# A change to a kernel

A Trainium2 kernel in raw Bass. Each change is traced through the code before it is run; then its result is given, and at the end why.

## The inputs

From the reference program:

~~~python
D_MODEL = 1024
BATCH = 1
SEQ = 256
DEPTH = 2
MLA_HEADS = 6
MLA_Q_RANK = 384
MLA_KV_RANK = 256
MLA_NOPE = 64
MLA_ROPE = 32
MLA_QK = MLA_NOPE + MLA_ROPE
MLA_V = 64
DIFF_HEADS = 4
DIFF_QK = 64
DIFF_V = 2 * DIFF_QK
GQA_HEADS = 6
GQA_KV_HEADS = 2
GQA_GROUP = GQA_HEADS // GQA_KV_HEADS
GQA_DIM = 64
GRID_W = 64
Q_BLOCK = 128
ROPE_THETA = 10000.0
EPS = 1e-6
FFN_HIDDEN = -(-(8 * D_MODEL) // (3 * 256)) * 256
IN_SIZES = [
    MLA_Q_RANK, MLA_KV_RANK, MLA_ROPE,
    DIFF_HEADS * 2 * DIFF_QK, DIFF_HEADS * 2 * DIFF_QK, DIFF_HEADS * DIFF_V,
    GQA_HEADS * GQA_DIM, GQA_KV_HEADS * GQA_DIM, GQA_KV_HEADS * GQA_DIM,
]
IN_WIDTH = sum(IN_SIZES)
IN_OFFSETS = [int(v) for v in np.cumsum(IN_SIZES)[:-1]]
MIX_WIDTH = MLA_HEADS * MLA_V + DIFF_HEADS * DIFF_V + GQA_HEADS * GQA_DIM
HEAD_DIM = 64
NA_HEADS = 8
NA_WIDTH = NA_HEADS * HEAD_DIM
NA_KH_MAX = 8
NA_KW = 16
NA_QCOLS = 16
NA_KCOLS = NA_QCOLS + NA_KW
SW_HEADS = 8
SW_KV_HEADS = 2
SW_WINDOW = 128
def setup_inputs(seed=0):
    out = dict(first_inputs(seed))
    for name, value in second_inputs(seed + 1).items():
        if name != "x":
            out[name + "_2"] = value
    return out
def setup_inputs(seed=0):
    import zlib
    import numpy as np
    out = dict(_drawn_inputs(seed))
    spreads = {}
    factors = {'mla_q_norm': 8.0,
     'mla_kv_norm': 8.0,
     'mla_q_gain': 8.0,
     'mla_k_gain': 8.0,
     'diff_q_gain': 4.109,
     'diff_k_gain': 3.832,
     'diff_out_gain': 4.325,
     'gqa_q_gain': 8.0,
     'gqa_k_gain': 8.0,
     'ffn_norm': 3.022,
     'emb_ln_g_2': 7.748,
     'emb_ln_b_2': 7.743,
     'b_gate_2': 34.288,
     'na_rpb_2': 8.0,
     'sw_sink_2': 64.0}
    for name, (base, spread) in spreads.items():
        noise = np.random.default_rng([zlib.crc32(name.encode()), seed]).standard_normal(out[name].shape)
        drawn = base * np.exp(spread * noise) if base else spread * noise
        out[name] = __import__('jax').numpy.asarray(drawn.astype(out[name].dtype))
    for name, factor in factors.items():
        out[name] = (out[name] * factor).astype(out[name].dtype)
    return out
~~~

## The kernel

This version passes the check below. Parts that the changes do not touch are left out, as marked.

~~~python
import math
from contextlib import ExitStack
import numpy as np
import concourse.bass as bass
from concourse import mybir
F32 = mybir.dt.float32
F32R = mybir.dt.float32r
I32 = mybir.dt.int32
U32 = mybir.dt.uint32
ALU = mybir.AluOpType
ACT = mybir.ActivationFunctionType
AX = mybir.AxisListType
P = 128
S = 256
TB = S // P
# ... lines 16 to 23 left out
MH, MQR, MKVR, MNOPE, MROPE, MV = 6, 384, 256, 64, 32, 64
MQK = MNOPE + MROPE
DH, DQ = 4, 64
DV = 2 * DQ
GH, GKV, GD = 6, 2, 64
# ... lines 29 to 37 left out
MIX = MH * MV + DH * DV + GH * GD
O_ORDER = [3, 4, 5, 6, 0, 1, 2, 7, 8, 9]
# ... lines 40 to 74 left out
H_GROUPED = sum(halves_of(w) for _, w in chunks_in1()[5:])
# ... lines 76 to 86 left out
def stream_order():
    order = list(range(TOTAL))
    late = sum(halves_of(w) for _, w in chunks_in1()[4:])
    for l in range(LAYERS):
# ... lines 91 to 94 left out
        order[b:b + H_O] = [b + k for k in O_ORDER]
# ... lines 96 to 104 left out
A_KV = A_QA + TB * MH * MQK
A_KA = A_KV + TB * MH * (MNOPE + MV)
A_MLA = A_KA + TB * MH * MQK
A_T3 = A_MLA + TB * MH * (MQK + MROPE)
A_END = A_T3
N_QK1 = 2 * DH + GH // GKV + 1
N_QK = N_QK1 + 2 * MH - 2 * DH
# ... lines 112 to 118 left out
N_MAP1 = 2 * DH + GH + MH
# ... lines 120 to 129 left out
ROPEW = 2 * (MQK + DQ + GD)
F_MQ, F_MK, F_DQ, F_DK, F_GQ, F_GK = 0, MQK, 2 * MQK, 2 * MQK + DQ, 2 * MQK + 2 * DQ, 2 * MQK + 2 * DQ + GD
R_G, R_GS, R_OG, R_LAM = 0, ROPEW, 2 * ROPEW, 2 * ROPEW + DV
# ... lines 133 to 146 left out
POOL_BEFORE = [sum(p < n for p in POOL_LO) for n in range(TOTAL + 1)]
class Count:
    def __init__(self):
        self.base, self.n, self.saved = 0, 0, []
    def at(self, d=0):
        return self.base + (self.n + d)
    def enter(self, i, per):
        self.saved.append((self.base, self.n, per))
        self.base = self.base + (i * per + self.n)
        self.n = 0
    def leave(self, trips):
        base, n, per = self.saved.pop()
        assert self.n == per, (self.n, per)
        self.base, self.n = base, n + trips * per
# ... lines 161 to 163 left out
class Stream:
    def __init__(self):
        self.s, self.periods = 0, 0
    def half(self, d=0):
        s = self.s + d
        return s, self.periods
    def done(self, d=0):
        return self.periods * PERIOD + (self.s + d + 1)
def build(nc, A):
    ctx = ExitStack()
    with ctx:
        def sb(name, shape, dt=F32):
            return ctx.enter_context(nc.sbuf_tensor(name, shape, dt))
        def sem(name):
            return ctx.enter_context(nc.semaphore(name))
# ... lines 179 to 182 left out
        KX = MIX // P
        x_hi = sb("x_hi", [P, KX, S], F32R)
        x_lo = sb("x_lo", [P, KX, S], F32R)
        O = sb("O", [P, TB, MIX])
# ... lines 187 to 192 left out
        PP = sb("PP", [P, 4, TB, S])
        PT = sb("PT", [P, 2, TB, S])
# ... lines 195 to 202 left out
        bank = [ctx.enter_context(nc.psum_tensor(f"bank{i}", [P, 512], F32)) for i in range(8)]
        XS = O[:, :, 0:D]
# ... lines 205 to 222 left out
        x_sets = [(x_hi, x_lo), (qk_l[:, 0:KD, :], qk_l[:, KD:2 * KD, :])]
# ... lines 224 to 228 left out
        BG = PP[:, 0:2, :, :].rearrange("p b t n -> p (b t n)")
        BG2 = PT[:, :, :, :].rearrange("p b t n -> p (b t n)")
        t1, t2 = BG, BG2
        sc_mla = arena[:, A_MLA:A_T3]
        hT_hi, hT_lo = x_hi[:, KD:KD + 2, :], x_lo[:, KD:KD + 2, :]
        at = [0]
# ... lines 235 to 241 left out
        negm, psum_, rsum, esink = sm(16), sm(16), sm(16), sm(8)
# ... lines 243 to 297 left out
        p_ready = sem("p_ready")
# ... lines 299 to 301 left out
        o_full = sem("o_full")
        o_done = sem("o_done")
# ... lines 304 to 307 left out
        bc_full, bc_done = sem("bc_full"), sem("bc_done")
        na_gated = sem("na_gated")
        sw_full = sem("sw_full")
        p_scaled = sem("p_scaled")
        ot_full, ot_hi, ot_lo = sem("ot_full"), sem("ot_hi"), sem("ot_lo")
        yg_src = sem("yg_src")
        yg_hi = sem("yg_hi")
# ... lines 315 to 320 stand in the diff
        ht_full = sem("ht_full")
        ht_hi = sem("ht_hi")
        ht_lo = sem("ht_lo")
        rw_split = sem("rw_split")
        lg_full = sem("lg_full")
        top_done = sem("top_done")
        exp_done = sem("exp_done")
# ... lines 328 to 340 left out
        def split_hi(e, st, d):
            s, n = st.half(d)
            slot = s % RAW
            e.wait_ge(raw_in[slot], (n + (s // PERIOD + 1)) * 16)
            wait(e, w_used, st.done(d) - SPLIT)
            nc.scalar.copy(w_hi[:, s % SPLIT, :], raw[:, slot, :]).then_inc(hi_done, 1)
        def split_lo(e, st, d, done):
            s, n = st.half(d)
            e.wait_ge(hi_done, st.done(d))
            e.tensor_tensor(w_lo[:, s % SPLIT, :], raw[:, s % RAW, :], w_hi[:, s % SPLIT, :].bitcast(F32),
                            ALU.subtract).then_inc(done, 1)
        def lo_ready(s, n=0):
            if s in POOL_LO:
                return lo_pool, POOL_BEFORE[s] + 1
            return lo_done, n * PERIOD + (s + 1 - POOL_BEFORE[min(s, TOTAL)])
        class Eng:
            def __init__(self, e, kind):
                self.e, self.kind = e, kind
                self.st = Stream()
                self.src, self.tp = Count(), Count()
# ... lines 361 to 366 stand in the diff
                self.pa, self.pd = Count(), Count()
                self.b2 = 0
                self.map = Count()
                self.ff = Count()
                self.ln = Count()
                self.chain = Count()
            def link(self, ins):
                ins.then_inc(dve_step, 1)
                self.chain.n += 1
                self.e.wait_ge(dve_step, self.chain.at())
            def half_step(self, use=None):
                if self.kind == "pe":
                    s, n = self.st.half()
# ... lines 380 to 397 left out
        def tp_stage(E, src, blocks, k0, gain=None, parts=1, banks=(4, 5, 6, 7), between=None):
            e = E.e
            E.pairs = (blocks + 1) // 2
            for b0 in range(0, blocks, 2):
# ... lines 402 to 412 left out
                elif E.kind == "act":
                    e.wait_ge(tp_full, E.tp.at(1))
                    if gain is None:
                        i = nc.scalar.copy(x_hi[:, k0 + b0:k0 + b0 + nb, :], pb.rearrange("p (b n) -> p b n", n=S))
                    else:
                        for b in range(nb):
                            i = nc.scalar.activation(x_hi[:, k0 + b0 + b, :], pb[:, b * S:(b + 1) * S], ACT.Copy,
                                                     scale=gain[:, b0 + b:b0 + b + 1])
                    i.then_inc(tp_hi, 1)
                elif E.kind == "dve":
                    e.wait_ge(tp_hi, E.tp.at(1))
                    if gain is None:
                        i = e.tensor_tensor(x_lo[:, k0 + b0:k0 + b0 + nb, :], pb.rearrange("p (b n) -> p b n", n=S),
                                            x_hi[:, k0 + b0:k0 + b0 + nb, :].bitcast(F32), ALU.subtract)
                    else:
                        for b in range(nb):
                            i = e.scalar_tensor_tensor(x_lo[:, k0 + b0 + b, :], pb[:, b * S:(b + 1) * S],
                                                       gain[:, b0 + b:b0 + b + 1],
                                                       x_hi[:, k0 + b0 + b, :].bitcast(F32), ALU.mult, ALU.subtract)
# ... lines 432 to 445 left out
        def need_rs(E, n=None):
# ... lines 447 to 462 left out
        def norm_transposes(E, gain, banks, first=False):
# ... lines 464 to 466 left out
        def gemm_cols(E, width, evac_act, evac_dve, fresh=False, aside=None, kn=KD, b=None):
# ... lines 468 to 476 left out
            for hx in range(nh):
                if fresh:
                    need(E, hx * per)
                def use(wh, wl, hx=hx):
                    stride = HALF // per
                    for j in range(per):
                        k = hx * per + j
                        w = slice(j * stride, j * stride + width)
                        for tb in range(TB):
                            t = slice(tb * P, (tb + 1) * P)
                            i = mm3(e, bank[b + tb][:, 0:width], x_hi[:, k, t], x_lo[:, k, t], wh[:, w], wl[:, w],
# ... lines 488 to 492 left out
            if E.kind == "act":
                e.wait_ge(w_used, E.st.done(-1))
                evac_act(bank[b]).then_inc(acc_act, 1)
            if E.kind == "dve":
                e.wait_ge(w_used, E.st.done(-1))
                evac_dve(bank[b + 1]).then_inc(acc_dve, 1)
            E.acc.n += 1
        def gemm_rows(E, nh, k0, b0=0):
            e = E.e
            for hx in range(nh):
                need(E, k0 + hx)
                def use(wh, wl, hx=hx):
                    for tb in range(TB):
                        t = slice(tb * P, (tb + 1) * P)
                        for c in range(2):
                            w = slice(c * 512, (c + 1) * 512)
                            i = mm3(e, bank[b0 + 2 * tb + c][:, :], x_hi[:, k0 + hx, t], x_lo[:, k0 + hx, t],
# ... lines 510 to 512 left out
        def scalar_rows(E, fn, b0=0):
            if E.kind == "dve":
                E.e.wait_ge(w_used, E.st.done(-1))
# ... lines 516 to 551 left out
        def unit(E, bk, dst, srcs, w=P, scale=1.0, gains=None, lag=1):
# ... lines 553 to 557 left out
            if E.kind == "pe":
                wait(e, qk_lo, E.qk.at(1 - lag))
                for b, src in enumerate(srcs):
# ... lines 561 to 571 left out
            if E.kind == "dve":
                e.wait_ge(qk_hi, E.qk.at(1))
                if gains is None:
                    i = e.scalar_tensor_tensor(lo, p3, scale, hi.bitcast(F32), ALU.mult, ALU.subtract)
                else:
                    for b in range(nb):
                        i = e.scalar_tensor_tensor(lo[:, b, :], p3[:, b, :], gains[:, b:b + 1],
                                                   hi[:, b, :].bitcast(F32), ALU.mult, ALU.subtract)
# ... lines 580 to 583 left out
        def attention(E, maps, aside, act_copies=False, units=None, lag=1):
            e = E.e
            M = len(maps)
            O_BANK = bank[3]
            def by_act(m):
                return act_copies or m % 2 == 0
            def copied(m):
                n = sum(by_act(j) == by_act(m) for j in range(m + 1))
                return (pt_act, E.pa.at(n)) if by_act(m) else (pt_dve, E.pd.at(n))
            def copy(m):
                g = E.map.at(m)
                e.wait_ge(pt_full, g + 1)
                wait(e, o_full, g + 1 - 2)
                src = bank[2][:, :].rearrange("p (k n) -> p k n", k=TB)
                if E.kind == "act":
# ... lines 599 to 606 stand in the diff
                m = step
                if m < M:
                    a = maps[m]
                    g = E.map.at(m)
                    sc2 = slice(2 * (m % 8), 2 * (m % 8) + 2)
                    pair = a.get("pair")
                    if E.kind == "pe" and pair != 1:
                        two = maps[m:m + 2] if pair == 0 else [a]
                        for x in two:
# ... lines 616 to 618 left out
                        wait(e, mx_done, g if pair == 0 else g - 1)
                        for tb in range(TB):
                            t = slice(tb * P, (tb + 1) * P)
                            for part in range(3):
                                for n, x in enumerate(two):
                                    (qb, q0, q1), (kb, k0, k1) = x["q"], x["k"]
                                    q = (qk_l if part == 2 else qk_t)[q0:q1, qb, t]
                                    k = (qk_l if part == 1 else qk_t)[k0:k1, kb, :]
# ... lines 627 to 630 left out
                    if E.kind == "dve" and pair != 1:
# ... lines 632 to 634 left out
                        for n, x in enumerate(maps[m:m + 2] if pair == 0 else [a]):
                            e.wait_ge(s_full, g + n + 1)
                            wait(e, pt_full, g + n + 1 - 4)
                            for tb in range(TB):
                                j = 2 * ((m + n) % 8) + tb
                                i = e.tensor_tensor_reduce(PP[:, (m + n) % 4, tb, :],
                                                           bank[(m + n) % 2][:, tb * S:(tb + 1) * S],
                                                           zero.to_broadcast([P, S]), x["rows"][:, tb:tb + 1], 3.0e38,
                                                           ALU.add, ALU.min, negm[:, j:j + 1])
                            i.then_inc(mx_done, 1)
                    if E.kind == "act":
                        e.wait_ge(mx_done, g + 1)
                        for tb in range(TB):
                            j = 2 * (m % 8) + tb
                            i = nc.scalar.activation(PP[:, m % 4, tb, :], PP[:, m % 4, tb, :], ACT.Exp,
                                                     bias=negm[:, j:j + 1], scale=-1.0,
                                                     accum_out=psum_[:, j:j + 1])
                        i.then_inc(p_ready, 1)
                m = step - lag
                if 0 <= m < M:
# ... lines 655 to 661 stand in the diff
                        for kb in range(TB):
                            for tb in range(TB):
                                i = e.transpose(tbk[:, kb * S + tb * P:kb * S + (tb + 1) * P],
                                                PP[:, m % 4, tb, kb * P:(kb + 1) * P], ident[:, :])
                        i.then_inc(pt_full, 1)
# ... lines 667 to 673 stand in the diff
                    ob = O_BANK
                    sc2 = slice(2 * (m % 8), 2 * (m % 8) + 2)
                    if E.kind == "pe":
                        if m == 0:
                            wait(e, acc_act, values)
                            wait(e, acc_dve, values)
                        e.wait_ge(*copied(m))
                        wait(e, o_done, g)
                        for tb in range(TB):
                            for kb in range(TB):
                                i = e.matmul(ob[:, tb * w:(tb + 1) * w], PT[:, m % 2, kb, tb * P:(tb + 1) * P],
                                             a["v"](kb), start=kb == 0, stop=kb == TB - 1)
                        i.then_inc(o_full, 1)
                    if E.kind == "dve":
                        e.wait_ge(p_ready, g + 1)
                        E.link(e.reciprocal(rsum[:, sc2], psum_[:, sc2]))
                        if a.get("minus"):
                            E.link(e.tensor_scalar(rsum[:, sc2], rsum[:, sc2], nlam[:, 0:1], None, ALU.mult))
                        e.wait_ge(o_full, g + 1)
                        src = ob[:, 0:TB * w].rearrange("p (t n) -> p t n", t=TB)
                        r = rsum[:, sc2].unsqueeze(2).to_broadcast([P, TB, w])
                        if a.get("minus"):
                            for tb in range(TB):
                                j = 2 * (m % 8) + tb
                                i = e.scalar_tensor_tensor(a["out"][:, tb], src[:, tb], rsum[:, j:j + 1],
# ... lines 699 to 701 left out
                        i.then_inc(o_done, 1)
                early = units and not units(step, True)
                if early and E.kind != "dve":
                    units(step)
                aside(step)
                if early and E.kind == "dve":
                    units(step)
                if units and units(step, True):
                    if E.kind == "pe" and step < M + lag:
                        e.wait_ge(*copied(step - lag))
# ... lines 712 to 717 stand in the diff
            M = len(maps)
            def copied(m):
                return (pt_act, E.pa.at(m // 2 + 1)) if m % 2 == 0 else (pt_dve, E.pd.at(m // 2 + 1))
            def copy(m):
                e.wait_ge(pt_full, E.map.at(m) + 1)
                wait(e, ot_full, pairs_before + m // 2)
                src = bank[2][:, :].rearrange("p (k n) -> p k n", k=TB)
                if E.kind == "act":
                    nc.scalar.copy(PT[:, m % 2, :, :], src).then_inc(pt_act, 1)
                else:
                    e.tensor_copy(PT[:, m % 2, :, :], src).then_inc(pt_dve, 1)
            def scores(two, m):
                for i, a in enumerate(two):
                    e.wait_ge(a.get("made", qk_lo), a["ready"]())
                wait(e, mx_done, E.map.at(m))
                for tb in range(TB):
                    t = slice(tb * P, (tb + 1) * P)
                    for step in range(3):
                        for i, a in enumerate(two):
                            (qb, q0, q1), (kb, k0, k1) = a["q"], a["k"]
                            q = (qk_l if step == 2 else qk_t)[q0:q1, qb, t]
                            k = (qk_l if step == 1 else qk_t)[k0:k1, kb, :]
# ... lines 740 to 742 left out
            for step in range(M + 2):
                if E.kind == "act" and step % 2 == 1 and step <= M:
                    copy(step - 1)
                m = step
                if m < M:
                    a = maps[m]
                    g = E.map.at(m)
                    sc2 = slice(2 * (m % 4), 2 * (m % 4) + 2)
                    if E.kind == "pe" and m % 2 == 0:
                        scores(maps[m:m + 2], m)
                    if E.kind == "dve":
                        e.wait_ge(s_full, g + 1)
                        a["bias_wait"](E)
                        wait(e, p_ready, g + 1 - 2)
# ... lines 757 to 762 left out
                    if E.kind == "act":
                        e.wait_ge(mx_done, g + 1)
                        wait(e, pt_full, g + 1 - 2)
                        if "sink" in a:
                            nc.scalar.activation(esink[:, sc2], negm[:, sc2], ACT.Exp, bias=a["sink"], scale=1.0)
                        for tb in range(TB):
                            j = 2 * (m % 4) + tb
                            i = nc.scalar.activation(PP[:, m % 2, tb, :], SS[:, m % 2, tb, :], ACT.Exp,
                                                     bias=negm[:, j:j + 1], scale=-1.0,
                                                     accum_out=psum_[:, j:j + 1])
                        i.then_inc(p_ready, 1)
                    if E.kind == "dve":
                        if m % 2 == 0 and m:
                            copy(m - 1)
                        e.wait_ge(p_ready, g + 1)
                        if "sink" in a:
                            E.link(e.tensor_tensor(psum_[:, sc2], psum_[:, sc2], esink[:, sc2], ALU.add))
                        E.link(e.reciprocal(rsum[:, sc2], psum_[:, sc2]))
                        for tb in range(TB):
                            j = 2 * (m % 4) + tb
                            i = e.tensor_scalar(PP[:, m % 2, tb, :], PP[:, m % 2, tb, :], rsum[:, j:j + 1], None,
# ... lines 784 to 786 left out
                if 0 <= m < M:
                    if E.kind == "pe":
                        e.wait_ge(p_scaled, 2 * pairs_before + m + 1)
                        if m:
                            e.wait_ge(*copied(m - 1))
                        for kb in range(TB):
                            for tb in range(TB):
                                i = e.transpose(bank[2][:, kb * S + tb * P:kb * S + (tb + 1) * P],
                                                PP[:, m % 2, tb, kb * P:(kb + 1) * P], ident[:, :])
                        i.then_inc(pt_full, 1)
                    if E.kind == "dve" and m == M - 1:
                        copy(m)
                if step >= 3 and step % 2 == 1:
                    p = (step - 3) // 2
                    half = slice(p % 2 * S, p % 2 * S + S)
                    n = pairs_before + p + 1
                    if E.kind == "pe":
                        e.wait_ge(*copied(2 * p))
                        e.wait_ge(*copied(2 * p + 1))
                        wait(e, ot_lo, n - 2)
                        for kb in range(TB):
                            for c in range(2):
                                i = e.matmul(bank[3][c * HD:(c + 1) * HD, half], maps[2 * p + c]["v"](kb),
                                             PT[:, c, kb, :], start=kb == 0, stop=kb == TB - 1)
                        i.then_inc(ot_full, 1)
                    if E.kind == "act":
                        e.wait_ge(ot_full, n)
                        nc.scalar.copy(OT_hi[:, p, :], bank[3][:, half]).then_inc(ot_hi, 1)
                    if E.kind == "dve":
                        e.wait_ge(ot_hi, n)
                        e.tensor_tensor(OT_lo[:, p, :], bank[3][:, half], OT_hi[:, p, :].bitcast(F32),
                                        ALU.subtract).then_inc(ot_lo, 1)
                aside(step)
            E.pa.n += M // 2
            E.pd.n += M // 2
            E.map.n += M
# ... lines 823 to 833 left out
        def copy_act(dst):
            return lambda b: nc.scalar.copy(dst, b)
        def first_layer(E, l):
# ... lines 837 to 839 left out
            nd, ng = 2 * DH, GH + GKV
# ... lines 841 to 843 left out
            at_d = at_m + 2 * TB * MH
            assert at_d + TB * DH <= N_RS
# ... lines 846 to 887 left out
            def latent_squares(part):
                if part == 0:
# ... lines 890 to 893 left out
                    if E.kind == "act":
                        e.wait_ge(hs_src, E.hs.at())
                        for j, (c, n) in enumerate(((C_CQ, MQR), (C_CKV, MKVR))):
# ... lines 897 to 909 left out
            def latent_blocks(which):
# ... lines 911 to 914 left out
                places = [(pair_of(b_cq), 0, 2), (pair_of(b_cq + 2, 1), 2, 1),
                          ((x_hi[:, KD:KD + nk, :], x_lo[:, KD:KD + nk, :]), nq, nk)]
# ... lines 917 to 920 left out
            def diff_blocks(j, q):
                c, b0 = (C_DQ, 0) if q else (C_DK, DH)
# ... lines 923 to 926 left out
            def gain_column():
                if E.kind == "pe":
                    e.wait_ge(tab_in, (l + 1) * 48)
                    e.wait_ge(qk_lo, E.qk.at())
                    e.transpose(bank[0][:, 0:P], rowv[:, R_OG:R_OG + DV], ident[:, :]).then_inc(og_full, 1)
# ... lines 932 to 945 left out
            def latent_rows(kn, n, b0, tiles, dst, j, aside):
# ... lines 947 to 964 left out
                if E.kind in ("act", "dve"):
                    e.wait_ge(w_used, E.st.done(-1))
# ... lines 967 to 994 left out
            def latent_heads(step):
                y = sc_mla[:, 0:TB * MH * MQK]
                z = sc_mla[:, TB * MH * MQK:TB * MH * (MQK + MROPE)]
                q4 = QA.rearrange("p t (h d) -> p t h d", h=MH)
                k4 = KA.rearrange("p t (h d) -> p t h d", h=MH)
                kn = KV.rearrange("p t (h d) -> p t h d", h=MH)[:, :, :, 0:MNOPE]
                kr = columns(C_KR, MROPE).unsqueeze(2)
                nq_, yk = TB * MH, y[:, 0:TB * MH * MNOPE]
                at_mk = at_m + nq_
                ksq = arena[:, A_KA:A_KA + TB * MH * MNOPE]
                if step == 0:
                    evacuated()
                    squares(E, (heads_view(y, MH, MQK), q4), (heads_view(ksq, MH, MNOPE), kn))
                if step == 1:
                    if E.kind == "dve":
                        e.wait_ge(hs_done, E.hs.at())
                        sums(E, at_m, MH, MQK, y)
                        sums(E, at_mk, MH, MNOPE, ksq)
# ... lines 1013 to 1016 left out
                        E.link(e.tensor_tensor(m, m, ssk.unsqueeze(2).to_broadcast([P, TB, MH]), ALU.add))
# ... lines 1018 to 1022 left out
                if step == 2 and E.kind == "dve":
                    zq = heads_view(z, MH, MROPE)
                    E.link(crossed(E, q4, MH, F_MQ, [(MNOPE, MROPE)], zq, MNOPE))
                    E.link(e.tensor_tensor(q4, q4, over_heads(CT[:, :, F_MQ:F_MQ + MQK], MH), ALU.mult))
                    E.link(e.tensor_tensor(q4[:, :, :, MNOPE:MQK], q4[:, :, :, MNOPE:MQK], zq, ALU.add))
                if step == 3 and E.kind == "dve":
# ... lines 1029 to 1031 left out
                    E.link(e.tensor_tensor(heads_view(yk, MH, MNOPE), kn,
                                           over_heads(CT[:, :, F_MK:F_MK + MNOPE], MH), ALU.mult))
                    E.link(e.tensor_tensor(kr1, kr1, kr2, ALU.add))
                if step == 4 and E.kind == "dve":
                    need_rs(E, rows_made["mla"])
                    e.tensor_tensor(k4[:, :, :, 0:MNOPE], heads_view(yk, MH, MNOPE), scales(at_mk, MH, MNOPE), ALU.mult)
                    kb = kr1.rearrange("p (t h d) -> p t h d", t=TB, h=1)
                    for tb in range(TB):
                        r = rs[:, at_mk + tb * MH:at_mk + (tb + 1) * MH].unsqueeze(2).to_broadcast([P, MH, MROPE])
                        i = e.tensor_tensor(k4[:, tb, :, MNOPE:MQK], kb[:, tb].to_broadcast([P, MH, MROPE]), r,
# ... lines 1042 to 1056 left out
            def tables(part):
# ... lines 1058 to 1072 left out
                if E.kind == "dve" and part == 3:
                    e.wait_ge(lam_exp, l + 1)
                    E.link(e.tensor_tensor(nlam[:, :], lame[:, 1:2], lame[:, 0:1], ALU.subtract))
# ... lines 1076 to 1087 left out
            latent_rows(nk, MH * (MNOPE + MV) // 2, 0, (x_hi[:, KD:KD + nk, :], x_lo[:, KD:KD + nk, :]), KV, at_l + 2,
                        beside_ukv)
            latent_rows(nq, MH * MQK // 2, 4, pair_of(b_cq, nq), QA, at_l, beside_uq)
# ... lines 1091 to 1096 left out
            def grouped(part, c, h, f, at):
                x = four(c, h, GD)
                n = TB * h * GD
                y, z = sc_mla[:, 0:n], heads_view(sc_mla[:, n:2 * n], h, GD)
                turns = [(0, GD // 2), (GD // 2, GD // 2)]
                if part == 0:
                    evacuated()
                    squares(E, (y.rearrange("p (t n) -> p t n", t=TB), columns(c, h * GD)))
                    if c == C_GQ and E.kind == "dve":
                        crossed(E, x, h, f, turns, z, 0)
                if part == 1:
                    if E.kind == "dve":
                        e.wait_ge(hs_done, E.hs.at())
                        sums(E, at, h, GD, y)
                        mean(E, at, TB * h, GD, c == C_GQ).then_inc(ms_ready, 1)
# ... lines 1112 to 1114 left out
                if part == 2 and c == C_GQ:
                    if E.kind == "dve":
                        drain_dve(E)
                        E.link(e.tensor_tensor(x, x, over_heads(CT[:, :, f:f + GD], h), ALU.mult))
# ... lines 1119 to 1121 left out
                if part == 1 and c == C_GK and E.kind == "dve":
                    E.link(turned(E, x, h, f, turns, heads_view(y, h, GD), z, 0))
                    E.link(e.tensor_tensor(heads_view(y, h, GD), heads_view(y, h, GD), z, ALU.add))
                if part == 2 and c == C_GK:
                    if E.kind == "dve":
                        need_rs(E)
                        e.tensor_tensor(x, heads_view(y, h, GD), scales(at, h, GD), ALU.mult).then_inc(qk_src, 1)
                        drain_dve(E)
                    E.qks.n += 1
            def diff_norm(h0, part):
                n = DH // 2
                at = at_d + h0 * TB
                a = MH * MV + h0 * DV
                x3 = O[:, :, a:a + n * DV]
                x = x3.rearrange("p t (h d) -> p t h d", h=n)
                y = sc_mla[:, 0:TB * n * DV]
# ... lines 1138 to 1140 left out
                if part == 1:
                    if E.kind == "dve":
                        e.wait_ge(hs_done, E.hs.at())
                        sums(E, at, n, DV, y)
                        mean(E, at, TB * n, DV, False).then_inc(ms_ready, 1)
                    rsqrt(E, at, TB * n)
                    rows_made["norm", h0] = E.rs.at()
                if part == 2:
                    if E.kind == "dve":
                        need_rs(E, rows_made["norm", h0])
                        e.tensor_tensor(x, x, scales(at, n, DV), ALU.mult).then_inc(qk_src, 1)
                    E.qks.n += 1
            def column_halves(j, b):
                c, n = chunks_in1()[j]
                per = HALF // n if n == 256 else 2
                for hx in range(KD // per):
                    def use(wh, wl, hx=hx):
                        for i2 in range(per):
                            k = hx * per + i2
                            w = slice(i2 * (HALF // per), i2 * (HALF // per) + n)
                            for tb in range(TB):
                                t = slice(tb * P, (tb + 1) * P)
                                i = mm3(e, bank[b + tb][:, 0:n], x_hi[:, k, t], x_lo[:, k, t], wh[:, w], wl[:, w],
                                        k == 0, k == KD - 1)
                        return i
                    E.half_step(use)
                    yield
                E.acc.n += 1
                if E.kind in ("act", "dve"):
                    e.wait_ge(w_used, E.st.done(-1))
                if E.kind == "act":
                    nc.scalar.mul(H[:, 0, c:c + n], bank[b][:, 0:n], rsx[:, 0:1]).then_inc(acc_act, 1)
# ... lines 1173 to 1179 stand in the diff
                        t = slice(tb * P, (tb + 1) * P)
                        for c in range(2):
                            w = slice(c * 512, (c + 1) * 512)
                            i = mm3(e, bank[4 + 2 * tb + c][:, :], x_hi[:, k, t], x_lo[:, k, t], wh[:, w], wl[:, w],
                                    n == 0, n == H_O - 1)
# ... lines 1185 to 1190 stand in the diff
                E.half_step(use)
            def out_unit(bk, k, n, map_end, scale=1.0, lag=1):
                if E.kind == "pe":
                    e.wait_ge(o_done, E.map.at(map_end))
                unit(E, bk, (x_hi[:, k:k + n, :], x_lo[:, k:k + n, :]), [blk(O, (k + i) * P) for i in range(n)],
                     scale=scale, lag=lag)
# ... lines 1197 to 1203 stand in the diff
                        e.wait_ge(qk_src, made["mla"])
                        if step == 8:
                            e.wait_ge(acc_act, E.acc.at())
                            e.wait_ge(acc_dve, E.acc.at())
                    bk = 6 + step % 2 if step < 8 else 4 + step % 2
                    unit(E, bk, pair_of(place(2 * h), 2, MQK), [blk(QA, h * MQK, MQK), blk(KA, h * MQK, MQK)], w=MQK,
                         lag=2)
                    ready[h] = E.qk.at()
                if step == 11:
# ... lines 1213 to 1218 left out
                    out_unit(6, 3, 2, 2 * DH, scale=og_col[:, 0:1], lag=2)
                if step == 12 or step == 13:
# ... lines 1221 to 1224 left out
                    ready[MH] = E.qk.at()
                if step == 13:
                    if E.kind == "pe":
                        e.wait_ge(qk_src, made["diff23"])
                    out_unit(7, 5, 2, 2 * DH, scale=og_col[:, 0:1], lag=2)
                if step == 15:
# ... lines 1231 to 1240 stand in the diff
                    if step == 0 and E.kind == "pe":
                        wait(e, acc_act, E.acc.at())
                        wait(e, acc_dve, E.acc.at())
                    next(gq, None)
                if step in (8, 9, 10):
# ... lines 1246 to 1253 stand in the diff
                if step in (6, 7, 8):
                    if step == 8:
                        grouped(0, C_GQ, GH, F_GQ, at_g)
                    else:
                        diff_norm(0, step - 6)
                if step == 9:
# ... lines 1260 to 1265 left out
                if step in (10, 11):
                    diff_norm(DH // 2, step - 10)
                if step == 11:
                    grouped(0, C_GK, GKV, F_GK, at_g + TB * GH)
                if step == 12:
                    diff_norm(DH // 2, 2)
# ... lines 1272 to 1275 left out
            def rows(at, n):
# ... lines 1277 to 1279 left out
            maps = []
            for h in range(DH):
                for c in range(2):
                    o = MH * MV + h * DV
                    maps.append(dict(pair=c, **first(2 * h + c, at_q, 2 * TB * DH),
                                     q=(h, c * 64, c * 64 + 64), k=(DH + h, c * 64, c * 64 + 64),
                                     rows=rows(at_q + 2 * h + c, 2 * DH), rows_made=lambda: rows_made["diff"],
                                     width=DV, minus=c == 1, ready=lambda h=h: diff_ready[h // 2],
                                     v=lambda kb, h=h: H[:, kb, C_DV + h * DV:C_DV + (h + 1) * DV],
                                     out=O[:, :, o:o + DV]))
            for h in range(MH):
                maps.append(dict(**first(h, at_m, TB * MH), q=(place(2 * h), 0, MQK), k=(place(2 * h + 1), 0, MQK), rows=rows(at_m + h, MH), rows_made=lambda: rows_made["mla"], width=MV,
                                 ready=lambda h=h: ready[h],
                                 v=lambda kb, h=h: KV[:, kb, h * P + MNOPE:(h + 1) * P],
                                 out=O[:, :, h * MV:(h + 1) * MV]))
            for i in range(GH):
                kv = i % GKV
                h = kv * gg + i // GKV
                maps.append(dict(pair=kv, **first(i, at_g, TB * GH), q=(b_gq + h % gg, kv * 64, kv * 64 + 64), k=(b_gq + gg, kv * 64, kv * 64 + 64),
# ... lines 1299 to 1307 stand in the diff
            add_to_x(E, 1.0, bank[4:8])
            norm_transposes(E, colg[:, l, CG_FFN:CG_FFN + KD], (0, 1))
            if l + 1 < LAYERS:
                pool_tables(E, l + 1)
            else:
                pool_ln(E, 0)
            tail = ffn(E, FF1 // FC, TB, scaled=True)
# ... lines 1315 to 1317 left out
            if E.kind == "dve":
                e.wait_ge(w_used, E.st.done(-1))
            add_to_x(E, 1.0, bank[4:8])
        def ffn(E, nc_, tbs, t0=0, hook=None, scaled=False, chain=0, enter=None):
# ... lines 1322 to 1332 left out
            def gu_half(hx, fresh=False, t0=t0, b0=0, free=False, xs=(x_hi, x_lo)):
# ... lines 1334 to 1347 left out
            def turn(step=None, hook=hook, hT=(hT_hi, hT_lo)):
# ... lines 1349 to 1362 left out
                if E.kind == "act":
                    e.wait_ge(ht_full, n)
                    if tbs == 1:
                        i = nc.scalar.copy(hT_hi[:, :, 0:T], both)
                    else:
                        for f in range(2):
                            i = nc.scalar.copy(hT_hi[:, f, 0:T], tr[f])
                    (more(step) or i).then_inc(ht_hi, 1)
                if E.kind == "dve":
                    e.wait_ge(ht_hi, n)
                    if tbs == 1:
                        i = e.tensor_tensor(hT_lo[:, :, 0:T], both, hT_hi[:, :, 0:T].bitcast(F32), ALU.subtract)
                    else:
                        for f in range(2):
                            i = e.tensor_tensor(hT_lo[:, f, 0:T], tr[f], hT_hi[:, f, 0:T].bitcast(F32), ALU.subtract)
                    (more(step) or i).then_inc(ht_lo, 1)
            def act_mul(b0=0):
                n = E.ff.at(1)
                if E.kind == "act":
                    e.wait_ge(w_used, E.st.done(-1))
# ... lines 1383 to 1465 left out
            if enter is not None:
                def part(tb, hx, wh, wl):
                    t = slice(tb * P, (tb + 1) * P)
                    for j in range(2):
                        k = 2 * hx + j
                        w = slice(j * 512, (j + 1) * 512)
                        i = mm3(e, bank[early + tb][:, :], x_hi[:, k, t], x_lo[:, k, t], wh[:, w], wl[:, w],
# ... lines 1473 to 1499 left out
        def ffn_tail(E, turn, a_hi, a_lo):
            e = E.e
            b_hi, b_lo = qk_t[:, 0:2, :], qk_l[:, 0:2, :]
            def half(h, tb, inc):
# ... lines 1504 to 1514 left out
            def tail(skew):
                if E.kind == "pe":
                    e.wait_ge(ht_lo, E.ff.at(-1))
                    half(0, 0, None)
                    if skew:
                        half(1, 0, None)
                    turn(hT=(b_hi, b_lo))
                    half(0, 1, w_used)
                    if not skew:
                        half(1, 0, None)
                        half(1, 1, w_used)
                    e.wait_ge(ht_lo, E.ff.at())
                    half(2, 0, None)
                    if skew:
                        half(3, 0, tb_full)
                        half(1, 1, w_used)
                    half(2, 1, w_used)
                    if not skew:
                        half(3, 0, None)
                    half(3, 1, w_used)
# ... lines 1535 to 1545 left out
        def ln_add(E, tb, alpha, banks, landed=None):
# ... lines 1547 to 1589 left out
        def tb_blocks(E, tb, banks):
            e = E.e
            t = slice(tb * P, (tb + 1) * P)
            for u in range(2):
# ... lines 1594 to 1602 left out
                if E.kind == "act":
                    e.wait_ge(tp_full, E.tp.at(1))
                    nc.scalar.copy(x_hi[:, ks, t], p3).then_inc(tp_hi, 1)
                if E.kind == "dve":
                    e.wait_ge(tp_hi, E.tp.at(1))
                    e.tensor_tensor(x_lo[:, ks, t], p3, x_hi[:, ks, t].bitcast(F32), ALU.subtract).then_inc(tp_lo, 1)
                E.tp.n += 1
        def crossing(E, alpha, tail, part, routed=False):
# ... lines 1611 to 1674 left out
        def second_mixer(E, l, enter):
# ... lines 1676 to 1698 left out
            def projected(b0, blk, scale):
                for _ in rows_halves(b0):
                    pass
                if E.kind in ("act", "dve"):
                    if E.kind == "act":
                        e.wait_ge(w_used, E.st.done(-1))
                    for j in range(2):
# ... lines 1706 to 1709 left out
                        else:
                            e.wait_ge(proj_hi, n_proj + blk // 2 + j + 1)
                            e.scalar_tensor_tensor(lo, src, scale, hi.bitcast(F32), ALU.mult,
                                                   ALU.subtract).then_inc(proj_lo, 1)
            def token_halves(b0, c, n):
# ... lines 1715 to 1730 left out
                if E.kind in ("act", "dve"):
                    e.wait_ge(w_used, E.st.done(-1))
# ... lines 1733 to 1737 left out
                if E.kind == "act":
                    nc.scalar.copy(in_order(H2[:, 0, at:at + n]), as_laid(bank[b0][:, 0:n])).then_inc(acc_act, 1)
# ... lines 1740 to 1750 left out
            def values_out():
                E.acc.n += 1
                if E.kind in ("act", "dve"):
                    e.wait_ge(w_used, E.st.done(-1))
                if E.kind == "act":
                    nc.scalar.copy(H2[:, 0, 0:W_NA], bank[4][:, :]).then_inc(acc_act, 1)
                if E.kind == "dve":
                    e.tensor_copy(H2[:, 1, 0:W_NA], bank[5][:, :]).then_inc(acc_dve, 1)
            def gates_out(b0, c):
                if E.kind == "act":
                    if c == 0:
                        e.wait_ge(bc_done, l + 1)
                    e.wait_ge(w_used, E.st.done(-1))
# ... lines 1764 to 1772 left out
            def bias_columns():
# ... lines 1774 to 1777 left out
                if E.kind == "act":
                    e.wait_ge(bc_full, l + 1)
                    nc.scalar.copy(bcol[:, :], bank[4][:, 0:N_GATE]).then_inc(bc_done, 1)
# ... lines 1781 to 1844 left out
            def gated(j):
# ... lines 1846 to 1848 left out
                if E.kind == "dve":
# ... lines 1850 to 1852 left out
                    else:
                        e.wait_ge(w_used, E.st.done(-1))
# ... lines 1855 to 1857 left out
                    e.tensor_tensor(x_lo[:, b, :], z, x_hi[:, b, :].bitcast(F32), ALU.subtract).then_inc(yg_lo, 1)
                if E.kind == "act":
                    e.wait_ge(yg_src, n)
                    nc.scalar.copy(x_hi[:, b, :], z).then_inc(yg_hi, 1)
            def out_half(k):
                if E.kind == "pe":
                    e.wait_ge(yg_lo, (KD // 2) * l + k // 2 + 1)
                    if k == 0:
                        e.wait_ge(na_gated, l + 1)
                def use(wh, wl):
                    for tb in range(TB):
                        i = out_part(tb, k, wh, wl)
                    return i
                E.half_step(use)
# ... lines 1872 to 1935 left out
            maps = []
# ... lines 1937 to 1979 left out
        def split_router(E):
            e = E.e
            if E.kind == "act":
                nc.scalar.copy(rw[:, :, 0:NE], router[:, :, :]).then_inc(rw_split, 1)
            if E.kind == "dve":
                e.wait_ge(rw_split, 1)
                e.tensor_tensor(rw[:, :, NE:2 * NE], router[:, :, :], rw[:, :, 0:NE].bitcast(F32),
                                ALU.subtract).then_inc(rw_split, 1)
# ... lines 1988 to 1996 left out
        def moe(E, enter):
# ... lines 1998 to 2004 left out
            if E.kind == "dve":
# ... lines 2006 to 2021 left out
                e.tensor_tensor(dv.unsqueeze(2), m3[:, :, 1:2], m3[:, :, 0:1], ALU.subtract).then_inc(top_done, 1)
# ... lines 2023 to 2073 left out
        def split_tokens(E, tb):
            if E.kind == "act":
                nc.scalar.copy(XT[0][:, tb, :], X[:, tb, :]).then_inc(xt_hi, 1)
            if E.kind == "dve":
                E.e.wait_ge(xt_hi, tb + 1)
                E.e.tensor_tensor(XT[1][:, tb, :], X[:, tb, :], XT[0][:, tb, :].bitcast(F32),
                                  ALU.subtract).then_inc(xt_lo, 1)
# ... lines 2081 to 2127 left out
        def gather_piece(E, p, buf, out=bank[2][:, 2 * P:4 * P], si=None):
# ... lines 2129 to 2157 left out
        def scatter(E, buf, first=False, last=False):
# ... lines 2159 to 2227 left out
        def output(E, n, buf):
            e = E.e
            if E.kind == "act":
                e.wait_ge(w_used, E.st.done(-1))
# ... lines 2232 to 2234 left out
            if E.kind == "dve":
                for c in range(2):
                    w = slice(c * 512, (c + 1) * 512)
                    e.wait_ge(ye_hi if c else ye_left_hi, n)
                    e.scalar_tensor_tensor(YE_lo[:, w], bank[4 + c][:, :], cw_slot[:, buf:buf + 1],
                                           YE_hi[:, w].bitcast(F32), ALU.mult, ALU.subtract).then_inc(
# ... lines 2241 to 2302 left out
        def pool_bias(E, l, step):
            h = step + NBT - 2
            if E.kind == "pool" and NBT - 1 <= h < NH:
                E.e.wait_ge(mx_done, E.map.at(step))
# ... lines 2307 to 2311 left out
        block = ctx.enter_context(nc.Block())
# ... lines 2313 to 2485 left out
~~~

## The check

Each version is built for the chip and then run in the instruction-level simulator with its race detector on. The run must end, and the outputs must be finite and agree with the reference within bounds. A version can fail by a data race, a semaphore race, a deadlock, NaN or inf, wrong values, a read of memory that it has not written, or a refusal by the build. The simulator fills memory that was never written with NaN and refuses most reads of bytes that still belong to an earlier tile.

## Change 1, to the kernel above

~~~diff
--- before.py
+++ after.py
@@ -315,6 +315,7 @@
         yg_lo = sem("yg_lo")
         lam_sum, lam_exp = sem("lam_sum"), sem("lam_exp")
         hs_src, hs_done = sem("hs_src"), sem("hs_done")
+        g_divided, gt_hi = sem("g_divided"), sem("gt_hi")
         og_full, og_done = sem("og_full"), sem("og_done")
         sil_done = sem("sil_done")
         h_ready = sem("h_ready")
@@ -361,6 +362,7 @@
                 self.acc = Count()
                 self.rs = Count()
                 self.hs = Count()
+                self.gd = Count()
                 self.xr = Count()
                 self.pairs = 0
                 self.qks, self.qk = Count(), Count()
@@ -599,8 +601,47 @@
                     nc.scalar.copy(PT[:, m % 2, :, :], src).then_inc(pt_act, 1)
                 else:
                     e.tensor_copy(PT[:, m % 2, :, :], src).then_inc(pt_dve, 1)
+            def columns_up_to(m):
+                return sum("block" in a for a in maps[:m + 1])
+            def divide(m):
+                sc2 = slice(2 * (m % 8), 2 * (m % 8) + 2)
+                e.wait_ge(p_ready, E.map.at(m) + 1)
+                E.link(e.reciprocal(rsum[:, sc2], psum_[:, sc2]))
+                for tb in range(TB):
+                    j = 2 * (m % 8) + tb
+                    i = e.tensor_scalar(PP[:, m % 4, tb, :], PP[:, m % 4, tb, :], rsum[:, j:j + 1], None, ALU.mult)
+                i.then_inc(g_divided, 1)
+            def column_products(m):
+                two, p = maps[m - 1:m + 1], columns_up_to(m) // 2 - 1
+                half = slice(p % 2 * S, p % 2 * S + S)
+                g = E.map.at(m - 1)
+                if E.kind == "pe":
+                    e.wait_ge(*copied(m))
+                    e.wait_ge(o_done, g)
+                    for kb in range(TB):
+                        for c, a in enumerate(two):
+                            r = a["block"][1]
+                            i = e.matmul(O_BANK[r * 64:(r + 1) * 64, half], a["v"](kb), PT[:, (m - 1 + c) % 2, kb, :],
+                                         start=kb == 0, stop=kb == TB - 1)
+                            if kb == TB - 1:
+                                i.then_inc(o_full, 1)
+                if E.kind == "act":
+                    e.wait_ge(o_full, g + 2)
+                    for a in two:
+                        k, r = a["block"]
+                        i = nc.scalar.copy(x_hi[r * 64:(r + 1) * 64, k, :], O_BANK[r * 64:(r + 1) * 64, half])
+                    i.then_inc(gt_hi, 1)
+                if E.kind == "dve":
+                    e.wait_ge(gt_hi, E.gd.at(2 * p + 2) // 2)
+                    for a in two:
+                        k, r = a["block"]
+                        rows = slice(r * 64, (r + 1) * 64)
+                        e.tensor_tensor(x_lo[rows, k, :], O_BANK[rows, half], x_hi[rows, k, :].bitcast(F32),
+                                        ALU.subtract).then_inc(o_done, 1)
             values = E.acc.at()
             for step in range(M + lag + 1):
+                if E.kind == "dve" and 0 < step <= M and "block" in maps[step - 1]:
+                    divide(step - 1)
                 m = step - lag
                 if 0 <= m < M and E.kind == "act" and by_act(m):
                     copy(m)
@@ -655,7 +696,10 @@
                     g = E.map.at(m)
                     tbk = bank[2]
                     if E.kind == "pe":
-                        e.wait_ge(p_ready, g + 1)
+                        if "block" in maps[m]:
+                            e.wait_ge(g_divided, E.gd.at(columns_up_to(m)))
+                        else:
+                            e.wait_ge(p_ready, g + 1)
                         if m:
                             e.wait_ge(*copied(m - 1))
                         wait(e, qk_lo, E.b2)
@@ -667,7 +711,9 @@
                     if E.kind == "dve" and not by_act(m):
                         copy(m)
                 m = step - lag - 1
-                if 0 <= m < M:
+                if 0 <= m < M and "block" in maps[m] and maps[m]["pair"] == 1:
+                    column_products(m)
+                if 0 <= m < M and "block" not in maps[m]:
                     a = maps[m]
                     g = E.map.at(m)
                     w = a["width"]
@@ -712,6 +758,7 @@
                     units(step)
             E.pa.n += sum(by_act(m) for m in range(M))
             E.pd.n += sum(not by_act(m) for m in range(M))
+            E.gd.n += columns_up_to(M - 1)
             E.map.n += M
         def paired_attention(E, maps, aside, pairs_before):
             e = E.e
@@ -1173,7 +1220,7 @@
                 if E.kind == "dve":
                     e.tensor_scalar(H[:, 1, c:c + n], bank[b + 1][:, 0:n], rsx[:, 1:2], None, ALU.mult).then_inc(
                         acc_dve, 1)
-            def out_half(n):
+            def out_half(n, done=0):
                 def use(wh, wl):
                     k = O_ORDER[n]
                     for tb in range(TB):
@@ -1185,6 +1232,8 @@
                     return i
                 if E.kind == "pe":
                     e.wait_ge(qk_lo, E.qk.at())
+                    if O_ORDER[n] >= 7:
+                        e.wait_ge(o_done, E.map.at(done))
                     if n == 0:
                         e.wait_ge(acc_act, E.acc.at())
                         e.wait_ge(acc_dve, E.acc.at())
@@ -1197,7 +1246,7 @@
             ready, made = {}, {}
             def units(step, ask=False):
                 if ask:
-                    return step in (15, 17, 19, 21)
+                    return step in (15, 17)
                 if 6 <= step < 6 + MH:
                     h = step - 6
                     if E.kind == "pe":
@@ -1231,10 +1280,6 @@
                     out_unit(2, 0, 2, 2 * DH + 4)
                 if step == 17:
                     out_unit(2, 2, 1, 2 * DH + 6)
-                if step == 19:
-                    out_unit(2, 7, 1, 2 * DH + 9)
-                if step == 21:
-                    out_unit(2, 8, 1, 2 * DH + 11)
             gq, gkv = column_halves(5, 4), column_halves(6, 6)
             def fill(step):
                 if step in (0, 2, 4, 6, 7):
@@ -1246,8 +1291,10 @@
                     if step == 8 and E.kind == "pe":
                         e.wait_ge(qk_lo, ready[1])
                     next(gkv, None)
-                if step >= 14:
+                if 14 <= step < 21:
                     out_half(step - 14)
+                if step == 22:
+                    out_half(7, 2 * DH + MH + 4)
                 if step in (1, 3, 5):
                     latent_heads(2 + step // 2)
                     made["mla"] = E.qks.at()
@@ -1299,9 +1346,9 @@
                                  rows=rows(at_g + 2 * (h % gg) + kv, GH), rows_made=lambda: rows_made["gqa"],
                                  width=GD, ready=lambda: ready[MH],
                                  v=lambda kb, kv=kv: H[:, kb, C_GV + kv * GD:C_GV + (kv + 1) * GD],
-                                 out=O[:, :, MH * MV + DH * DV + h * GD:MH * MV + DH * DV + (h + 1) * GD]))
+                                 block=((MH * MV + DH * DV + h * GD) // P, h % 2)))
             attention(E, maps, fill, act_copies=True, units=units, lag=2)
-            out_unit(2, 9, 1, 0)
+            out_half(8)
             out_half(9)
             if E.kind == "dve":
                 e.wait_ge(w_used, E.st.done(-1))
~~~

### Trace

**Step 1: the hunks.**
1. Semaphores `g_divided` and `gt_hi` are added.
2. `Eng` gets the Count `gd`.
3. `attention` gets `columns_up_to`, `divide` (PP, psum_, rsum) and `column_products` (bank 3, PT, x_hi, x_lo, o_full, o_done). A `divide(step - 1)` goes at the head of the loop on DVE.
4. The PE transposes of block maps wait on `g_divided` instead of `p_ready`.
5. Block maps take `column_products` instead of the old product.
6. `gd` advances by the number of block maps.
7. `out_half` gets `done` and an `o_done` wait for k >= 7.
8. Late unit steps shrink to 15 and 17, and the out_units for blocks 7, 8 and 9 go.
9. `fill` runs halves 0..6 at steps 14..20 and half 7 at step 22. Halves 8 and 9 come after attention.
10. The GQA maps carry `block` in place of `out`.

**Step 2: indices.** M = 8 + 6 + 6 = 20, lag = 2, and steps are 0..22. GQA maps are 14..19, with h = 0, 3, 1, 4, 2, 5. `(896 + 64h) // 128` and `h % 2` give (7,0), (8,1); (7,1), (9,0); (8,0), (9,1). Each pair uses both row halves once, and the six entries cover blocks 7, 8 and 9 fully. Block 7 holds O columns 896..1023, which are heads 0 and 1, so the layout matches the removed transposes.

**Step 3: the product.** `e.matmul(O_BANK[r*64:...], a["v"](kb), PT[:, slot, kb, :])` has lhsT [128 keys, 64] and rhs [128 keys, 256 queries]. The output is [64, 256], value dimension on partitions, as x_hi wants. It occupies 1 KiB of one bank. Could two open groups spoil each other, since kb is the outer loop? The Trainium skill's PSUM page makes the cleared region the bank times the written quadrants. Rows 0..63 and 64..127 are different quadrants, so each `start` leaves the other group's bits alone. A start also clears the bits of the other half in its quadrants, but that half holds a finished group and its data stay.

**Step 4: normalisation.** `divide(14)` runs at DVE step 15, waits for p_ready 15 (layer 0), links the reciprocal, scales PP slot 2 and increments g_divided to 1. PE transposes map 14 at step 16 after g_divided >= `gd.at(1)` = 1. Map 19 is divided at step 20 and transposed at step 21, with value 6. In layer 1, gd starts at 6 and the values run 7..12. The scalar operand `rsum[:, j:j+1]` is ordered behind its writer by `link`. Each query is a row of PP, so dividing before the transpose equals the old scaling of O. The next max pass into the same slot waits for pt_full of map m, which follows the division.

**Step 5: PT reuse.** Does the copy of map 16 overwrite slot 0 before the pair (14,15) has read it? `copy(16)` waits for o_full >= 16 + 1 - 2 = 15. o_full is 14 after map 13 and becomes 15 only at map 14's last kb matmul, whose earlier reads of slot 0 precede it in PE order. `copy(17)` waits for 16, reached by map 15's last matmul. Map 18 needs 17, from the pair (16,17). The reuse is guarded.

**Step 6: possible cycle through that delayed product.** PE step 18 runs scores 18 and 19, transposes map 16, then `column_products(15)`. The scores wait for mx_done 18, given by DVE at step 16. The transposes need g_divided 3, from DVE step 17, which needs exp(16) from ACT step 16. ACT step 16 first does `copy(14)`, which needs o_full 13: map 12, PE step 15. The products wait for copied(15), ACT step 17, whose o_full need is 14: map 13, PE step 16. They also wait for o_done 14, DVE step 16. ACT step 18 does `copy(16)` on o_full 15, then exp(18), then the evacuation on o_full 16. DVE step 18 does divide(17), the maxima of 18 and 19, then waits for gt_hi. The maxima for 19 need pt_full 16, from PE step 17, which needs g_divided 2 from DVE step 16. Every edge points to earlier or already issued work.

Last trips: PE step 20 uses o_done 16, from DVE step 18. PE step 22 uses o_done 18, from DVE step 20, and copied(19), from ACT step 21. No cycle appears.

**Step 7: evacuation.** ACT copies both row groups after `g + 2` and increments gt_hi once, on the second. DVE waits for `gd.at(2p+2)//2`: 1, 2, 3, and in layer 1 (6+2)//2 = 4, 5, 6, one increment per pair. Two DVE subtractions give o_done +2 per pair, so it stays equal to the map count. PE writes bank 3 only after all earlier o_done, ACT reads after both products and DVE after ACT, so no bank is shared at one time. ACT and DVE operands keep their partitions (0 or 64), and each subtraction has one PSUM input. The operands are legal.

**Step 8: x_hi and x_lo blocks 7..9.** Their earlier contents feed projections and latent products. The column halves end at step 10 and the latent rows precede attention. The first overwrite is at ACT step 18 behind a PE increment of o_full 16, and matmuls complete in program order by the tensor page. DVE inherits this through gt_hi. The MLA score operands are read from the qk_t/qk_l pair, not from x_hi or x_lo; only their block index there comes from `place`, which is left out.

**Step 9: values.** H columns C_GV come from the GKV projection at steps 8..10. PE `out_half(0)` at step 14 waits for acc_act and acc_dve at `E.acc.at()`, before the products at step 18.

**Step 10: output halves.** Halves 0..6 take k = 3,4,5,6,0,1,2. Blocks 0 and 1 come from the step-15 unit and are first used at step 18; block 2 comes from step 17 and is used at step 20. Half 7 reads block 7 after o_done `at(18)`, which covers maps 16 and 17. Halves 8 and 9 run after `map.n += M`, so `at(0)` is all 20 maps. Ten halves keep their order, and `n == 9` still stops the sum. Steps 19 and 21 now call `units` early, where no branch matches.

**Step 11: waits that left with the removed units.** Bank 2 was last read by copy(19), awaited by PE in `copied(19)`. Bank 3 is covered by o_done 20 before half 8. Bank 0/1 readers finish before g_divided 6. XS aliases O, whose last PE reads are the step-17 unit, ahead of the halves that w_used reports. E.qk advances less, equally on all engines. Two extra semaphores stand against the 256 on the core, of which some are reserved; the full count is not printed.

**Step 12: weighing.** No fault was found. The riskiest new access is the PT slot reuse with paired products, closed by `wait(e, o_full, g + 1 - 2)` and the per-map `i.then_inc(o_full, 1)`. The next is the direct write to blocks 7..9, ordered by o_full and o_done. What remains open is left-out placement and bookkeeping. The forecast is a pass.

Verdict before the run: it passes the check (chance of passing: 87 in 100).

### Result

The version passed the check. It also gave the right result on a Trainium2 chip.

## Why change 1 passed

A near version failed with a data race:

~~~text
PsumBankConflict: PSUM bank conflict (core 0): PE WRITE(bank3) and the earlier DVE READ(bank3) both use PSUM bank 3, partitions 0-31, and nothing orders them: the earlier instruction is DVE instruction #300 and engine PE is only synchronized with DVE instructions through #298.
Prior Instruction I-24109 : DVE TensorTensor out=[dt.float32r@x_lo_set+2304:[[2560, 64], [1, 256]]] in=[dt.float32@bank3_set+256:[[512, 64], [1, 256]], dt.float32@x_hi_set+2304:[[2560, 64], [1, 256]]] op=AluOpType.subtract  update:S[o_done]++1
[cut]
~~~

From that version to this one:

~~~diff
--- before.py
+++ after.py
@@ -618,5 +618,5 @@
                 if E.kind == "pe":
                     e.wait_ge(*copied(m))
-                    e.wait_ge(o_done, g if p == 0 else g - 2)
+                    e.wait_ge(o_done, g)
                     for kb in range(TB):
                         for c, a in enumerate(two):
~~~

The tightest place is bank 3, which all three engines share. PE writes a pair's products there, ACT copies them to `x_hi`, and DVE subtracts them into `x_lo`. `half = slice(p % 2 * S, p % 2 * S + S)` separates columns but stays in one bank. The deciding rule is the PSUM page's: engines must be kept apart by bank and quadrant, and disjoint columns still collide. The message applies it too.

`e.wait_ge(o_done, g)` keeps this right. For p = 2, g is 18 in layer 0, so both subtractions of maps 16 and 17 have finished.

The near version used `g - 2`, which is 16. Its message names a DVE read at `bank3_set+256`, the odd half, with `x_hi_set+2304`, which is block 9. That is map 17, block (9, 0), the second subtraction of p = 1. The PE write is then p = 2, in columns 0..255, on the same partitions 0-31.

PE was synchronized only through DVE #298, and the read is #300. Likely #298 is the last multiply of `divide(19)`, which PE awaits before transposing map 19. DVE issues both subtractions after it.

ACT reads need no wait of their own, since DVE waits on `gt_hi` before raising `o_done`. PT reuse is held separately by `wait(e, o_full, g + 1 - 2)`.

The trace in hindsight. Step 7 decided it: "PE writes bank 3 only after all earlier o_done" is exactly what the near version gave up. Step 6 had the values, 16 at PE step 20 and 18 at PE step 22, and they recount correctly. Step 12 ranked PT reuse first and did not name the bank 3 wait, while the near version's run points at the bank. Step 8 left the left-out `place` untraced, and step 11 leaned on an unprinted semaphore total. The pass settles both for the check: no race on blocks 7..9 and no refusal by the build. The correct chip result agrees with it.

To carry over. When a PSUM bank is split into column halves as a double buffer, check that the writing engine waits for every earlier read of the whole bank in those quadrants, and not only for reads of the half it is about to reuse.
